# A change to a kernel

A Trainium2 kernel in Tile. Each change is traced through the code before it is run; then its result is given, and at the end why.

## The inputs

From the reference program:

~~~python
D_MODEL = 1024
BATCH = 1
SEQ = 512
DEPTH = 1
HEAD_DIM = 64
DIFF_HEADS = 8
DIFF_VDIM = 2 * HEAD_DIM
NSA_HEADS = 16
NSA_GROUPS = 4
NSA_HPG = NSA_HEADS // NSA_GROUPS
CMP_BLOCK = 32
CMP_STRIDE = 16
CMP_HIDDEN = 256
SEL_BLOCK = 64
SEL_TOP = 16
WINDOW = 512
FORCED_SCORE = 1e4
D_FF = 4 * D_MODEL
ROPE_THETA = 10000.0
EPS = 1e-6
Q_BLOCK = 128
DIFF_QK = DIFF_HEADS * 2 * HEAD_DIM
DIFF_V = DIFF_HEADS * DIFF_VDIM
NSA_Q = NSA_HEADS * HEAD_DIM
NSA_KV = NSA_GROUPS * HEAD_DIM
NSA_GATE = NSA_HEADS * 3
MERGE_GATE = 2 * D_MODEL
COLUMN_SPLITS = (DIFF_QK, DIFF_QK, DIFF_V, NSA_Q, NSA_KV, NSA_KV, NSA_KV, NSA_KV, NSA_KV, NSA_KV, NSA_GATE, MERGE_GATE)
D_IN = DIFF_QK * 2 + DIFF_V + NSA_Q + 6 * NSA_KV + NSA_GATE + MERGE_GATE
DEPTH_2 = 2
N_HEADS_A = D_MODEL // HEAD_DIM
WIDTH_A = N_HEADS_A * HEAD_DIM
N_Q_HEADS_B = D_MODEL // HEAD_DIM
N_KV_HEADS_B = 4
GROUP_B = N_Q_HEADS_B // N_KV_HEADS_B
WIDTH_B = N_Q_HEADS_B * HEAD_DIM
WINDOW_2 = 128
def setup_inputs(seed=0):
    out = dict(first_inputs(seed))
    for name, value in second_inputs(seed + 1).items():
        if name != "x":
            out[name + "_2"] = value
    return out
def setup_inputs(seed=0):
    import zlib
    import numpy as np
    out = dict(_drawn_inputs(seed))
    spreads = {}
    factors = {'ln_mix_g': 3.172,
     'diff_q_norm_g': 5.131,
     'diff_k_norm_g': 6.444,
     'diff_lambda_q1': 8.0,
     'diff_lambda_k2': 3.293,
     'diff_subln_g': 5.649,
     'nsa_q_norm_g': 8.0,
     'nsa_k_norm_g': 8.0,
     'cmp_pos_k': 8.0,
     'cmp_pos_v': 3.539,
     'ln_mlp_g': 3.121,
     'norm_a_g_2': 8.0,
     'b_forget_2': 8.0,
     'qnorm_a_g_2': 8.0,
     'knorm_a_g_2': 8.0,
     'kv_norm_g_2': 8.0,
     'knorm_b_g_2': 8.0,
     'norm_b_g_2': 8.0,
     'qnorm_b_g_2': 8.0,
     'sinks_2': 55.136}
    for name, (base, spread) in spreads.items():
        noise = np.random.default_rng([zlib.crc32(name.encode()), seed]).standard_normal(out[name].shape)
        drawn = base * np.exp(spread * noise) if base else spread * noise
        out[name] = __import__('jax').numpy.asarray(drawn.astype(out[name].dtype))
    for name, factor in factors.items():
        out[name] = (out[name] * factor).astype(out[name].dtype)
    return out
~~~

## The kernel

This version passes the check below. Parts that the changes do not touch are left out, as marked.

~~~python
import math
from contextlib import ExitStack
import numpy as np
import concourse.bass as bass
import concourse.tile as tile
from concourse import mybir
from concourse._compat import with_exitstack
F32 = mybir.dt.float32
F32R = mybir.dt.float32r
I32 = mybir.dt.int32
AF = mybir.ActivationFunctionType
ALU = mybir.AluOpType
AX = mybir.AxisListType
P = 128
S = 512
D = 1024
NT = 4
EPS = 1e-6
BIG = 1e30
def _const_layout():
    off, cur = {}, 0
    for name, n in (("ident", 128), ("mc", 512), ("mcmp", 128), ("cos", 128), ("sin", 128),
                    ("cosc", 32), ("sinc", 32), ("ms", 256), ("invf", 8), ("u", 512)):
        off[name] = (cur, n)
        cur += n
    return off, cur
# ... lines 27 to 29 left out
    def put(name, a):
        o, w = off[name]
        c[:, o:o + w] = np.asarray(a, np.float32).reshape(P, w)
# ... lines 33 to 54 left out
    return c
def two_pi_parts(n=7, bits=8):
    from fractions import Fraction
    pi = Fraction(314159265358979323846264338327950288419716939937510582097494, 10 ** 59)
    rest, out = 2 * pi, []
    for _ in range(n):
        e = math.floor(math.log2(float(rest)))
        q = Fraction(2) ** (e - bits + 1)
        v = (rest // q) * q
        out.append(float(v))
        rest -= v
    return out
class Net:
    def __init__(self, ctx, tc, a, cst, out):
        self.tc, self.nc, self.a, self.out = tc, tc.nc, a, out
        nc = self.nc
        psum = bass.MemoryType.PSUM
        self.cp = ctx.enter_context(tc.tile_pool(name="cp", bufs=1))
        self.sp = ctx.enter_context(tc.tile_pool(name="sp", bufs=1))
        self.pp = ctx.enter_context(tc.tile_pool(name="pp", bufs=1, space=psum))
        self.dp = ctx.enter_context(tc.tile_pool(name="dp", bufs=1, space=bass.MemoryType.DRAM))
        self.n = 0
        self.cst_dram = cst
        self.c_off, _ = _const_layout()
        w = self.c_off["cos"][0]
        ct = self.cp.tile([P, w], F32, name="consts")
        nc.scalar.dma_start(ct, cst[:, :w])
        self.c = {k: ct[:, o:o + n] for k, (o, n) in self.c_off.items() if o < w}
        self.ident = self.c["ident"]
        self.mhalf = self.cp.tile([P, 16], F32, name="mhalf")
        nc.gpsimd.memset(self.mhalf, -0.5)
    BUFS = dict(b8=10, q4=4, wh=3, wr=2, xk=3, T3=3, T2=3, T01=3, p0=1, p1=3, st=5, nw=5, tab=3, sm=10, s16=30)
    PBUFS = dict(dn=3, s=2, tp=2, pv=1)
    def t(self, tag, shape, dt=F32):
        self.n += 1
        return self.sp.tile(shape, dt, tag=tag, name=f"{tag}_{self.n}", bufs=self.BUFS[tag])
    def ps(self, tag, shape):
        self.n += 1
        return self.pp.tile(shape, F32, tag=tag, name=f"ps{tag}_{self.n}", bufs=self.PBUFS[tag])
    def const(self, tag, first, last):
        o, (p, n) = self.c_off[first][0], self.c_off[last]
        v = self.t(tag, [P, p + n - o])
        self.nc.scalar.dma_start(v, self.cst_dram[:, o:p + n])
        return {k: v[:, a - o:a - o + m] for k, (a, m) in self.c_off.items() if o <= a <= p}
    def dram(self, name, shape):
        return self.dp.tile(shape, F32, name=name)
    def sm(self, n, dt=F32):
        return self.t("sm" if n > 16 else "s16", [P, n], dt)
    def vec(self, name, ap):
        n = ap.shape[-1]
        v = self.sm(n)
        self.nc.sync.dma_start(v, ap.partition_broadcast(P))
        return v
    def split(self, hi, lo, x):
        self.nc.scalar.copy(hi, x)
        self.nc.vector.tensor_sub(lo, x, hi.bitcast(F32))
    def split_scaled(self, hi, lo, x, s):
        self.nc.scalar.mul(hi, x, s)
        self.nc.vector.scalar_tensor_tensor(lo, x, s, hi.bitcast(F32), op0=ALU.mult, op1=ALU.subtract)
    def weights(self, w, nk, cols, gain=None, k0=0):
        nc = self.nc
        n = sum(c[1] for c in cols)
        per = 4 if n <= 256 else 3
        res = []
        k = 0
        while k < nk:
            m = min(per, nk - k)
            u = self.t("wh", [P, 2, m, n], F32R)
            hi, lo = u[:, 0], u[:, 1]
            raw = self.t("wr", [P, m, n])
            o = 0
            for c0, cn in cols:
                nc.sync.dma_start(
                    raw[:, :, o:o + cn],
                    w[(k0 + k) * P:(k0 + k + m) * P, c0:c0 + cn].rearrange("(c p) n -> p c n", p=P))
                o += cn
            if gain is None:
                nc.scalar.copy(hi, raw)
                nc.vector.tensor_sub(lo, raw, hi.bitcast(F32))
            else:
                for i in range(m):
                    g = gain[:, k0 + k + i:k0 + k + i + 1]
                    nc.scalar.mul(hi[:, i], raw[:, i], g)
                    nc.vector.scalar_tensor_tensor(lo[:, i], raw[:, i], g, hi[:, i].bitcast(F32),
                                                   op0=ALU.mult, op1=ALU.subtract)
            res.append([(hi[:, i], lo[:, i]) for i in range(m)])
            k += m
        return res
    def mm3(self, ps, left, right, start, stop):
        nc = self.nc
        (lh, ll), (rh, rl) = left, right
        nc.tensor.matmul(ps, lh, rh, start=start, stop=False)
        nc.tensor.matmul(ps, lh, rl, start=False, stop=False)
        nc.tensor.matmul(ps, ll, rh, start=False, stop=stop)
    def dense_tok(self, x, w, n, evac, single=False):
        nk = sum(len(u) for u in w)
        cut = lambda v, t: tuple(a[:, t * P:(t + 1) * P] for a in v)
        if single or n > 256:
            for t in range(NT):
                ps = self.ps("dn", [P, 1, n])
                k = 0
                for u in w:
                    for wk in u:
                        self.mm3(ps[:, 0], cut(x[k], t), wk, k == 0, k == nk - 1)
                        k += 1
                evac(ps, t, 1)
            return
        pss = [self.ps("dn", [P, 2, n]) for _ in range(2)]
        k0 = 0
        for u in w:
            last = k0 + len(u) == nk
            for t in range(NT):
                for i, wk in enumerate(u):
                    self.mm3(pss[t // 2][:, t % 2], cut(x[k0 + i], t), wk, k0 + i == 0 and t % 2 == 0,
                             last and i == len(u) - 1 and t % 2 == 1)
                if last and t % 2 == 1:
                    evac(pss[t // 2], t - 1, 2)
            k0 += len(u)
    def dense_feat(self, x, w, m, evac, halves=False):
        nk = sum(len(u) for u in w)
        cut = lambda v, j: tuple(a[:, j * P:(j + 1) * P] for a in v)
        pss = [self.ps("dn", [P, S]) for _ in range(m)]
        if halves:
            for h in range(2):
                for j in range(m):
                    k = 0
                    for u in w:
                        for wk in u:
                            self.mm3(pss[j][:, h * 256:(h + 1) * 256], cut(wk, j),
                                     tuple(v[:, h * 256:(h + 1) * 256] for v in x[k]), k == 0, k == nk - 1)
                            k += 1
                    if h == 1:
                        evac(j, pss[j])
            return
        k0 = 0
        for u in w:
            last = k0 + len(u) == nk
            for j in range(m):
                for i, wk in enumerate(u):
                    self.mm3(pss[j], cut(wk, j), x[k0 + i], k0 + i == 0, last and i == len(u) - 1)
                if last:
                    evac(j, pss[j])
            k0 += len(u)
    def rstd(self, ss, n, w, eps=None):
        nc = self.nc
        v = self.sm(w)
        if eps is None:
            nc.gpsimd.tensor_scalar(v, ss, 1.0 / n, EPS, op0=ALU.mult, op1=ALU.add)
        else:
            nc.vector.scalar_tensor_tensor(v, ss, 1.0 / n, eps, op0=ALU.mult, op1=ALU.add)
        r = self.sm(w)
        nc.gpsimd.tensor_tensor(r, v, self.mhalf[:, :w], op=ALU.pow)
        return r
    def feat_tiles(self):
        tl = [[self.t("b8", [P, 4, S], F32R) for _ in range(2)] for _ in range(2)]
        return tl, [(tl[0][k // 4][:, k % 4, :], tl[1][k // 4][:, k % 4, :]) for k in range(8)]
    def sumsq(self, x, acc):
        j = self.t("nw", [P, 512])
        n = x.shape[-1]
        self.nc.scalar.activation(j[:, :n], x, AF.Square, accum_out=acc)
# ... lines 215 to 228 left out
    def gain_row(self, ap):
        g = self.t("p0", [P, D])
        self.nc.sync.dma_start(g, ap.partition_broadcast(P))
        return g
    def rope_tab(self, gvec, scale, cos, sin, nt):
        nc = self.nc
        tab = self.t("tab", [P, 2, nt, 64]) if nt > 1 else self.cp.tile([P, 2, nt, 64], F32, name="tabc")
# ... lines 236 to 247 left out
    def head_norm(self, ps, nh):
        nc = self.nc
        v = ps.rearrange("p (h d) -> p h d", d=64)
        sq = self.t("nw", [P, nh, 64])
        nc.scalar.activation(sq.rearrange("p h d -> p (h d)"), ps, AF.Square)
        ss = self.sm(nh)
        nc.vector.tensor_reduce(ss, sq, axis=AX.X, op=ALU.add)
        return v, self.rstd(ss, 64, nh)
    def qk_rope(self, ps, tab, t0, nt, dst):
        nc = self.nc
        v, r = self.head_norm(ps.rearrange("p t n -> p (t n)"), nt * 4)
# ... lines 259 to 271 left out
        nc.vector.tensor_tensor(dst.rearrange("p t (h d) -> p t h d", d=64), y, u, op=ALU.add)
    def q_stacks(self, src, gain=None):
        nc = self.nc
        ps = self.ps("tp", [P, S])
        for t in range(NT):
            nc.tensor.transpose(ps[:, t * P:(t + 1) * P], src(t), self.ident)
        out = []
        for h in range(2):
            st = self.t("st", [P, S], F32R)
            a, b = slice(64 * h, 64 * h + 64), slice(64 - 64 * h, 128 - 64 * h)
            if gain is None:
                nc.scalar.copy(st[a], ps[a])
                nc.vector.tensor_sub(st[b], ps[a], st[a].bitcast(F32))
            else:
                nc.scalar.mul(st[a], ps[a], gain[a])
                nc.vector.scalar_tensor_tensor(st[b], ps[a], gain[a], st[a].bitcast(F32),
                                               op0=ALU.mult, op1=ALU.subtract)
            out.append(st)
        return out
    def k_stacks(self, src):
        nc = self.nc
        ps = self.ps("tp", [P, S])
        for t in range(NT):
            nc.tensor.transpose(ps[:, t * P:(t + 1) * P], src(t), self.ident)
        out = []
        for h in range(2):
            xk = self.t("xk", [P, 2, S], F32R)
            a, b = slice(64 * h, 64 * h + 64), slice(64 - 64 * h, 128 - 64 * h)
            self.split(xk[a, 0], xk[a, 1], ps[a])
            nc.sync.dma_start(xk[b].bitcast(F32), xk[a].bitcast(F32))
            out.append((xk[:, 0], xk[:, 1]))
        return out
    def etiles(self):
        e01 = self.t("T01", [P, 384])
        e2 = self.t("T2", [P, 384])
        e3 = self.t("T3", [P, 512])
        return [e01[:, 0:128], e01[:, 128:384], e2, e3]
    def scores(self, q, k, e, st, extra=None):
        nc = self.nc
        kh, kl = k
        for t in range(NT - 1, -1, -1):
# ... lines 313 to 316 left out
            nc.tensor.matmul(ps[:, :n], qt, kl[:, :n], start=False, stop=(extra is None))
            if extra is not None:
                fq, fk = extra
                nc.tensor.matmul(ps[:, :n], fq[:, t * P:(t + 1) * P], fk[:, :n], start=False, stop=True)
            nc.vector.tensor_tensor_reduce(e[t], ps[:, :n], self.c["mc"][:, S - n:], 1.0, 3e38,
                                           ALU.add, ALU.min, st[:, t:t + 1])
            nc.scalar.activation(e[t], e[t], AF.Exp, bias=st[:, t:t + 1], scale=-1.0,
                                 accum_out=st[:, 4 + t:5 + t])
    def scale_rows(self, e, r):
        for t in range(NT):
            self.nc.gpsimd.tensor_scalar(e[t], e[t], r[:, t:t + 1], 1.0, op0=ALU.mult, op1=ALU.mult)
    def p_transposed(self, e):
        nc = self.nc
        res = []
        for js in ((0,), (1,), (2, 3)):
            n = sum(4 - j for j in js) * P
            ps = self.ps("tp", [P, S])
            o = 0
            at = []
            for j in js:
                at.append((o, (4 - j) * P))
                for t in range(j, NT):
                    nc.tensor.transpose(ps[:, o:o + P], e[t][:, j * P:(j + 1) * P], self.ident)
                    o += P
            pt = self.t("p0" if js == (0,) else "p1", [P, 2, n], F32R)
            self.split(pt[:, 0], pt[:, 1], ps[:, :n])
            res += [(pt[:, 0, a:a + w], pt[:, 1, a:a + w]) for a, w in at]
        return res
    def pv(self, ov, pt, vs, start, stop):
        nc = self.nc
        for j in range(NT):
            for i in range(2):
                nc.tensor.matmul(ov[:, j * P:], vs(j), pt[j][i], start=(start and j == 0 and i == 0),
                                 stop=(stop and j == NT - 1 and i == 1))
    def o_merge(self, y, ov, h):
        nc = self.nc
        a, b = slice(64 * h, 64 * h + 64), slice(64 - 64 * h, 128 - 64 * h)
        tmp = self.t("nw", [P, S])
        nc.scalar.copy(tmp[a], ov[b])
        nc.vector.tensor_add(y[a], ov[a], tmp[a])
    def recip_rows(self, st, gate=None, extra=None):
        nc = self.nc
        r = self.sm(4)
        nc.vector.reciprocal(r, st[:, 4:8])
        if gate is not None:
            nc.vector.tensor_tensor(r, r, gate, op=ALU.mult)
        return r
    def load_x(self):
        x = self.a["x"]
        xs = []
        for i in range(2):
            xt = self.t("b8", [P, 2, D])
            for j in range(2):
                self.nc.sync.dma_start(xt[:, j], x[0, (2 * i + j) * P:(2 * i + j + 1) * P, :])
                xs.append(xt[:, j])
        return xs
    def norm_all(self, xs, g):
        tl, x = self.feat_tiles()
        for t in range(NT):
            ss = self.sm(2)
            for h in range(2):
                self.sumsq(xs[t][:, h * 512:(h + 1) * 512], ss[:, h:h + 1])
            s1 = self.sm(1)
            self.nc.vector.tensor_tensor(s1, ss[:, 0:1], ss[:, 1:2], op=ALU.add)
            self.norm_tile(tl, t, xs[t], s1, g)
        return x
    def sigm2(self, ps):
        th = self.t("nw", [P, S])
        self.nc.scalar.activation(th, ps, AF.Tanh, scale=0.5)
        return th
    def diff_setup(self):
# ... lines 388 to 399 left out
        nl = self.cp.tile([P, 1], F32, name="neglam")
# ... lines 401 to 403 left out
        sg = self.cp.tile([P, 1], F32, name="subln")
# ... lines 405 to 407 left out
    def diff_inproj(self, p):
        a = self.a
        w = a["w_in"][0]
        qk = [self.t("q4", [P, NT, 256]) for _ in range(2)]
        for i, c0 in ((1, 1024), (0, 0)):
            wt = self.weights(w, 8, [(c0 + 256 * p, 256)])
            self.dense_tok(self.h, wt, 256, lambda ps, t0, nt: self.qk_rope(
                ps, self.dtab[i], t0, nt, qk[i][:, t0:t0 + nt]))
        vs = self.t("b8", [P, NT, 2, 2, 128], F32R)
        wt = self.weights(w, 8, [(2048 + 256 * p, 256)])
        self.dense_tok(self.h, wt, 256, lambda ps, t0, nt: self.split(
            vs[:, t0:t0 + nt, :, 0, :], vs[:, t0:t0 + nt, :, 1, :],
            ps.rearrange("p t (h e) -> p t h e", e=128)))
        return qk, vs
    def diff_head(self, qk, vs, hh, dst):
# ... lines 423 to 426 left out
        for c in range(2):
            e, st = self.etiles(), self.sm(8)
            self.scores(q[c], ks[c], e, st)
            es.append(e)
            sts.append(st)
        r = self.recip_rows(sts[1])
        cf = self.sm(4)
        nc.vector.scalar_tensor_tensor(cf, sts[0][:, 4:8], self.neglam, r, op0=ALU.mult, op1=ALU.mult)
        for t in range(NT):
            nc.vector.scalar_tensor_tensor(es[0][t], es[1][t], cf[:, t:t + 1], es[0][t],
                                           op0=ALU.mult, op1=ALU.add)
        pt = self.p_transposed(es[0])
        o = self.t("nw", [P, NT, 128])
        for tp in range(2):
            po = self.ps("pv", [P, 2, 2, 128])
            for i in range(2):
                t = tp * 2 + i
                dst_ps = po[:, i].rearrange("p c e -> p (c e)")
                for j in range(t + 1):
                    rhs = vs[:, j, hh].rearrange("p c e -> p (c e)")
                    for part in range(2):
                        nc.tensor.matmul(dst_ps, pt[j][part][:, (t - j) * P:(t - j + 1) * P], rhs,
                                         start=(j == 0 and part == 0), stop=(j == t and part == 1))
            osl = o[:, tp * 2:tp * 2 + 2]
            nc.scalar.copy(osl, po[:, :, 0])
            nc.vector.tensor_add(osl, osl, po[:, :, 1])
        sq = self.t("nw", [P, NT, 128])
        nc.scalar.activation(sq, o, AF.Square)
        ss = self.sm(4)
        nc.vector.tensor_reduce(ss, sq, axis=AX.X, op=ALU.add)
        le = self.sm(4)
        nc.vector.scalar_tensor_tensor(le, sts[0][:, 4:8], EPS, sts[0][:, 4:8], op0=ALU.mult, op1=ALU.mult)
        r = self.rstd(ss, 128, 4, eps=le)
        nc.vector.tensor_tensor(o, o, r.unsqueeze(2).to_broadcast([P, NT, 128]), op=ALU.mult)
        ps = self.ps("tp", [P, S])
        for t in range(NT):
            nc.tensor.transpose(ps[:, t * P:(t + 1) * P], o[:, t], self.ident)
        self.split_scaled(dst[0], dst[1], ps, self.subln)
    def y_store(self, small=()):
        tiles = {}
        def get(k):
            if k in small:
                if k not in tiles:
                    tiles[k] = self.t("q4", [P, 1, 2, S], F32R)
                v = tiles[k][:, 0]
            else:
                if k // 2 * 2 not in tiles:
                    tiles[k // 2 * 2] = self.t("b8", [P, 2, 2, S], F32R)
                v = tiles[k // 2 * 2][:, k % 2]
            return v[:, 0], v[:, 1]
        return get
    def nsa_cmp_in(self):
# ... lines 479 to 481 left out
        for i in range(2):
            wt = self.weights(self.a["w_in"][0], 8, [(4096 + 256 * i, 256)])
            def ev(ps, t0, nt):
                s = self.t("nw", [P, nt, 256])
                nc.scalar.copy(s, ps)
                nc.sync.dma_start(
                    kc[t0 * P:(t0 + nt) * P, 256 * i:256 * i + 256].rearrange("(t p) n -> p t n", p=P), s)
            self.dense_tok(self.h, wt, 256, ev)
        self.ng = self.cp.tile([P, NT, 48], F32, name="ng")
        self.nk = [self.t("q4", [P, NT, 2, 2, 64]) for _ in range(2)]
        self.nvs = []
    def nsa_kv(self, i):
# ... lines 494 to 497 left out
        wt = self.weights(w, 8, cols)
        def ev(ps, t0, nt):
            if i == 0:
                nc.scalar.activation(ng[:, t0:t0 + nt], ps[:, :, 256:304], AF.Tanh, scale=0.5)
                nc.vector.tensor_scalar(ng[:, t0:t0 + nt], ng[:, t0:t0 + nt], 0.5, 0.5, op0=ALU.mult, op1=ALU.add)
            self.qk_rope(ps[:, :, 0:256], self.ntab[1 + i], t0, nt, [v[:, t0:t0 + nt, :, i] for v in self.nk])
        self.dense_tok(self.h, wt, sum(c[1] for c in cols), ev)
        self.nvs.append(self.v_inproj(w, c0 + 256))
    def v_inproj(self, w, c0, gain=None, x=None):
        vs = self.t("b8", [P, NT, 4, 2, 64], F32R)
        wt = self.weights(w, 8, [(c0, 256)], gain=gain)
        self.dense_tok(x or self.h, wt, 256, lambda ps, t0, nt: self.split(
            vs[:, t0:t0 + nt, :, 0, :], vs[:, t0:t0 + nt, :, 1, :],
            ps.rearrange("p t (h e) -> p t h e", e=64)))
        return vs
    def compress(self, i, pos, w1, w2):
        nc = self.nc
        kbs = []
        for half in range(2):
            kb = self.t("q4", [P, 16, 64])
            nc.gpsimd.memset(kb, 0.0)
            for g in range(4):
                src = self.kcvc[16 * half:, 256 * i + g * 64:256 * i + g * 64 + 64]
                nc.sync.dma_start(kb[g * 32:g * 32 + 31],
                                  bass.AP(src.tensor, src.offset, [[16 * 512, 31], [512, 16], [1, 64]]))
            kbs.append(kb.rearrange("p l d -> p (l d)"))
        pn = self.t("nw", [P, 128])
        nc.sync.dma_start(pn[:16], pos.rearrange("(a b) d -> a (b d)", b=2))
        pp = self.ps("tp", [P, S])
        nc.tensor.transpose(pp[:, :16], pn[:16], self.ident[:16, :16])
        pT = self.sm(16)
        nc.scalar.copy(pT, pp[:, :16])
        wt = self.weights(w1, 16, [(0, 256)])
        ps = self.ps("dn", [P, 256])
        for b in range(4):
            tp = self.ps("tp", [P, 4, P])
            for c in range(4):
                k = (b * 4 + c) % 8
                nc.tensor.transpose(tp[:, c], kbs[b // 2][:, k * P:(k + 1) * P], self.ident)
            y = self.t("nw", [P, 4, P])
            nc.vector.tensor_tensor(y, tp, pT[:, b * 4:b * 4 + 4].unsqueeze(2).to_broadcast([P, 4, P]), op=ALU.add)
            bt = self.t("p0", [P, 2, 4, P], F32R)
            self.split(bt[:, 0], bt[:, 1], y)
            for c in range(4):
                self.mm3(ps, (bt[:, 0, c], bt[:, 1, c]), wt[b][c], b == 0 and c == 0, b == 3 and c == 3)
        u = self.t("nw", [P, 256])
        nc.scalar.activation(u, ps, AF.Square)
        nc.vector.tensor_scalar(u, u, 0.044715, 1.0, op0=ALU.mult, op1=ALU.add)
        nc.vector.tensor_tensor(u, u, ps, op=ALU.mult)
        nc.scalar.activation(u, u, AF.Tanh, scale=math.sqrt(2.0 / math.pi))
        nc.vector.scalar_tensor_tensor(u, u, 1.0, ps, op0=ALU.add, op1=ALU.mult)
        nc.vector.tensor_scalar(u, u, 0.5, None, op0=ALU.mult)
        tp = self.ps("tp", [P, 2, P])
        for c in range(2):
            nc.tensor.transpose(tp[:, c], u[:, c * P:(c + 1) * P], self.ident)
        w2r = self.t("nw", [P, 2, 64])
        nc.sync.dma_start(w2r, w2.rearrange("(c p) d -> p c d", p=P))
        w2s = self.t("nw", [P, 2, 2, 64], F32R)
        self.split(w2s[:, 0], w2s[:, 1], w2r)
        return tp, w2s
    def compress_k(self):
        nc, a = self.nc, self.a
        tp, w2s = self.compress(0, a["cmp_pos_k"][0], a["cmp_k_w1"][0], a["cmp_k_w2"][0])
        hs = self.t("nw", [P, 2, 2, P], F32R)
        self.split(hs[:, 0], hs[:, 1], tp)
        ps = self.ps("dn", [P, 64])
        for k in range(2):
            self.mm3(ps, (hs[:, 0, k], hs[:, 1, k]), (w2s[:, 0, k], w2s[:, 1, k]), k == 0, k == 1)
        v, r = self.head_norm(ps, 1)
        y = self.t("nw", [P, 64])
        nc.vector.tensor_scalar(y, ps, r, None, op0=ALU.mult)
        u = self.t("nw", [P, 64])
        tab = self.ntabc
        nc.vector.tensor_tensor(u[:, 0:32], y[:, 32:64], tab[:, 1, 0, 0:32], op=ALU.mult)
        nc.vector.tensor_tensor(u[:, 32:64], y[:, 0:32], tab[:, 1, 0, 32:64], op=ALU.mult)
        nc.vector.tensor_tensor(y, y, tab[:, 0, 0], op=ALU.mult)
        nc.vector.tensor_tensor(y, y, u, op=ALU.add)
        kps = self.ps("tp", [P, P])
        nc.tensor.transpose(kps[:64], y, self.ident)
        kc = self.cp.tile([P, 2, P], F32R, name="kcmp")
# ... lines 578 to 580 left out
    def compress_v(self):
        nc, a = self.nc, self.a
        tp, w2s = self.compress(1, a["cmp_pos_v"][0], a["cmp_v_w1"][0], a["cmp_v_w2"][0])
        vc = self.cp.tile([P, 4, 2, 64], F32R, name="vcmp")
        ps = self.ps("dn", [P, 4, 64])
        hv = tp.rearrange("p c (g n) -> p c g n", n=32)
        hr = [self.t("q4", [P, 2, 4, 4, 32], F32R) for _ in range(2)]
        for c in range(2):
            src = hv[:, c].unsqueeze(2).to_broadcast([P, 4, 4, 32])
            self.split(hr[0][:, c], hr[1][:, c], src)
        for g in range(4):
            for k in range(2):
                self.mm3(ps[:, g], tuple(v[:, k, g].rearrange("p a b -> p (a b)") for v in hr),
                         (w2s[:, 0, k], w2s[:, 1, k]), k == 0, k == 1)
        self.split(vc[:, :, 0], vc[:, :, 1], ps)
        self.vcmp = vc
    def nsa_q(self, g):
        nq = self.t("q4", [P, NT, 256])
        wt = self.weights(self.a["w_in"][0], 8, [(3072 + 256 * g, 256)])
        self.dense_tok(self.h, wt, 256, lambda ps, t0, nt: self.qk_rope(
            ps, self.ntab[0], t0, nt, nq[:, t0:t0 + nt]))
        return nq
    def nsa_group(self, g, nq, ystore):
        nc = self.nc
        qs = []
        for p in range(2):
            qs += self.q_stacks(lambda t: nq[:, t, p * 128:(p + 1) * 128])
        sc = self.ps("s", [P, NT, 4, 32])
        for hh in range(4):
            for t in range(NT):
                qt = qs[hh][:, t * P:(t + 1) * P]
                for i in range(2):
                    nc.tensor.matmul(sc[:, t, hh], qt, self.kcmp[:, i, g * 32:(g + 1) * 32],
                                     start=(i == 0), stop=(i == 1))
        tt = self.t("nw", [P, NT, 4, 32])
        mb = self.c["mcmp"].rearrange("p (t n) -> p t n", n=32).unsqueeze(2).to_broadcast([P, NT, 4, 32])
        nc.vector.tensor_tensor(tt, sc, mb, op=ALU.add)
        t3 = tt.rearrange("p t h n -> p (t h) n")
        mt = self.sm(16)
        nc.vector.tensor_reduce(mt, t3, axis=AX.X, op=ALU.min)
        nc.vector.tensor_scalar(mt, mt, BIG * 0.1, None, op0=ALU.min)
        bc = lambda v: v.unsqueeze(2).to_broadcast([P, 16, 32])
        nc.vector.tensor_tensor(t3, t3, bc(mt), op=ALU.subtract)
        nc.scalar.activation(t3, t3, AF.Exp, scale=-1.0)
        l = self.sm(16)
        nc.vector.tensor_reduce(l, t3, axis=AX.X, op=ALU.add)
        nc.vector.tensor_scalar(l, l, 1e-30, None, op0=ALU.max)
        nc.vector.reciprocal(l, l)
        gv = self.ng.rearrange("p t (h c) -> p t h c", c=3)
        nc.vector.tensor_tensor(l.rearrange("p (t h) -> p t h", h=4), l.rearrange("p (t h) -> p t h", h=4),
                                gv[:, :, 4 * g:4 * g + 4, 0], op=ALU.mult)
        nc.vector.tensor_tensor(t3, t3, bc(l), op=ALU.mult)
        tp = self.ps("tp", [P, S])
        for t in range(NT):
            nc.tensor.transpose(tp[:, t * P:(t + 1) * P], tt[:, t].rearrange("p h n -> p (h n)"), self.ident)
        pc = self.t("xk", [P, 2, S], F32R)
        self.split(pc[:, 0], pc[:, 1], tp)
        ks = self.k_stacks(lambda t: self.nk[g // 2][:, t, g % 2].rearrange("p b d -> p (b d)"))
        for p in range(2):
            y = self.t("nw", [P, S])
            for h in range(2):
                hh = 2 * p + h
                pts = []
                for b in range(2):
                    e, st = self.etiles(), self.sm(8)
                    self.scores(qs[hh], ks[b], e, st)
                    r = self.recip_rows(st, gate=gv[:, :, 4 * g + hh, 1 + b])
                    self.scale_rows(e, r)
                    pts.append(self.p_transposed(e))
                ov = self.ps("pv", [P, S])
                rows = slice(32 * hh, 32 * hh + 32)
                vcg = self.vcmp[rows, g].rearrange("p c d -> p (c d)")
                for i in range(2):
                    nc.tensor.matmul(ov, vcg, pc[rows, i], start=(i == 0), stop=False)
                for b in range(2):
                    self.pv(ov, pts[b], lambda j: self.nvs[b][:, j, g].rearrange("p c d -> p (c d)"),
                            False, b == 1)
                self.o_merge(y, ov, h)
            hi, lo = ystore(2 * g + p)
            self.split(hi, lo, y)
    def block1_mix(self):
        nc, a = self.nc, self.a
# ... lines 663 to 699 left out
            def ev_p(j, ps):
                s = self.t("nw", [P, S])
                nc.scalar.copy(s, ps)
                nc.sync.dma_start(pd[2 * c + j], s)
            self.dense_feat(ydl, wp, 2, ev_p)
        def gate(i, c):
            wg = self.weights(a["w_in"][0], 8, [(5680 + 1024 * i + 256 * c, 256)])
            self.dense_feat(self.h, wg, 2, lambda j, ps: nc.sync.dma_start(ths[i][2 * c + j], self.sigm2(ps)))
# ... lines 708 to 718 left out
            def ev(j, ps):
                k = 2 * c + j
                th = [self.t("nw", [P, S]) for _ in range(2)]
                for i in range(2):
                    nc.sync.dma_start(th[i], ths[i][k])
                pr = self.t("nw", [P, S])
                nc.sync.dma_start(pr, pd[k])
                nc.vector.scalar_tensor_tensor(pr, th[0], 1.0, pr, op0=ALU.add, op1=ALU.mult)
                nc.vector.scalar_tensor_tensor(th[1], th[1], 1.0, ps, op0=ALU.add, op1=ALU.mult)
                th = th[1]
                nc.vector.tensor_tensor(th, th, pr, op=ALU.add)
                self.split_scaled(mt[k][0], mt[k][1], th, 0.5)
# ... lines 731 to 741 left out
            def ev(ps, t0, nt):
                x = xt[t0 // 2][:, t0 % 2:t0 % 2 + nt, 256 * c:256 * c + 256]
                nc.vector.tensor_add(x, x, ps)
                for i in range(nt):
                    t = t0 + i
                    self.sumsq(x[:, i], ss[:, t * 4 + c:t * 4 + c + 1])
                    if c == 3:
                        s1 = self.sm(1)
                        nc.vector.tensor_reduce(s1, ss[:, t * 4:t * 4 + 4], axis=AX.X, op=ALU.add)
                        evac_last(t, xt[t // 2][:, t % 2], s1)
# ... lines 752 to 760 left out
                def ev(j, ps):
                    hi, lo = act(2 * c + j)
                    r = self.t("nw", [P, S])
                    nc.scalar.activation(r, ps, AF.Relu)
                    nc.vector.tensor_tensor(r, r, ps, op=ALU.mult)
                    self.split(hi, lo, r)
# ... lines 767 to 770 left out
                def ev(ps, t0, nt):
                    x = xt[t0 // 2][:, t0 % 2:t0 % 2 + nt, 256 * c:256 * c + 256]
                    nc.vector.tensor_add(x, x, ps)
                    if qt < 3:
                        return
                    for i in range(nt):
                        t = t0 + i
                        self.sumsq(x[:, i], ss[:, t * 4 + c:t * 4 + c + 1])
                        if c == 3:
                            s1 = self.sm(1)
                            nc.vector.tensor_reduce(s1, ss[:, t * 4:t * 4 + 4], axis=AX.X, op=ALU.add)
                            evac_last(t, xt[t // 2][:, t % 2], s1)
# ... lines 783 to 792 left out
            def ev(ps, t0, nt):
                if f:
                    nc.vector.tensor_tensor(fl[:, t0], ps[:, 0, 256:272], self.bf, op=ALU.add)
                if nt == 1:
                    src = ps[:, 0, 0:256]
                else:
                    src = ps.rearrange("p t n -> p (t n)")
                v, r = self.head_norm(src, nt * 4)
                nc.vector.tensor_tensor(qk[i][:, t0:t0 + nt].rearrange("p t (h d) -> p (t h) d", d=64), v,
                                        r.unsqueeze(2).to_broadcast([P, nt * 4, 64]), op=ALU.mult)
# ... lines 803 to 806 left out
    def fox_decay(self, fl):
# ... lines 808 to 810 left out
        W = 64
# ... lines 812 to 819 left out
        d = self.sm(W)
        nc.vector.scalar_tensor_tensor(d, u1, -1.0, e, op0=ALU.add, op1=ALU.subtract)
        nc.vector.reciprocal(u1, u1)
        nc.vector.tensor_tensor(d, d, u1, op=ALU.mult)
        nc.vector.tensor_tensor(ln, ln, d, op=ALU.subtract)
        nc.vector.scalar_tensor_tensor(ln, x, 0.0, ln, op0=ALU.min, op1=ALU.subtract)
        lf = ln.rearrange("p (t h) -> p t h", h=16)
        ps = self.ps("tp", [P, S])
# ... lines 828 to 831 left out
        cc = self.t("nw", [P, S])
        nc.scalar.copy(cc[:16], ps[:16])
        one = self.t("nw", [P, S])
        nc.vector.memset(one[:16], 1.0)
        for i in range(3):
            nc.sync.dma_start(dq[:, i], one[:16])
            nc.sync.dma_start(dk[:, 3 + i], one[:16])
            part = self.t("nw", [P, S], F32R)
            nc.scalar.copy(part[:16], cc[:16])
            pf = part.bitcast(F32)
            nc.sync.dma_start(dk[:, i], pf[:16])
            neg = self.t("nw", [P, S], F32R)
            nc.scalar.mul(neg[:16], pf[:16], -1.0)
            nc.sync.dma_start(dq[:, 3 + i], neg[:16].bitcast(F32))
            if i < 2:
                nc.vector.tensor_sub(cc[:16], cc[:16], pf[:16])
        self.foxq, self.foxk = dq, dk
    def fox_group(self, gi, qk, vs, ystore):
        nc, a = self.nc, self.a
        fq = self.t("st", [P, S], F32R)
        fk = self.t("st", [P, S], F32R)
        for b in range(4):
            nc.sync.dma_start(fq[32 * b:32 * b + 6].bitcast(F32), self.foxq[4 * gi + b])
            nc.sync.dma_start(fk[32 * b:32 * b + 6].bitcast(F32), self.foxk[4 * gi + b])
        sg = self.gate_chunks(self.h, a["w_in_a_2"][0], 3088 + 256 * gi)
        for p in range(2):
            qs = self.q_stacks(lambda t: qk[0][:, t, p * 128:(p + 1) * 128], gain=self.gqk)
            ks = self.k_stacks(lambda t: qk[1][:, t, p * 128:(p + 1) * 128])
            y = self.t("nw", [P, S])
            for h in range(2):
                hh = 2 * p + h
                e, st = self.etiles(), self.sm(8)
                rows = slice(32 * hh, 32 * hh + 6)
                self.scores(qs[h], ks[h], e, st, extra=(fq[rows], fk[rows]))
                self.scale_rows(e, self.recip_rows(st))
                pt = self.p_transposed(e)
                ov = self.ps("pv", [P, S])
                self.pv(ov, pt, lambda j: vs[:, j, hh].rearrange("p c d -> p (c d)"), True, True)
                self.o_merge(y, ov, h)
            nc.vector.tensor_tensor(y, y, sg[p], op=ALU.mult)
            hi, lo = ystore(2 * gi + p)
            self.split_scaled(hi, lo, y, 0.5)
    def gate_chunks(self, x, w, c0, gain=None):
        nc = self.nc
        wt = self.weights(w, 8, [(c0, 256)], gain=gain)
        res = []
        def ev(j, ps):
            g = self.t("st", [P, S])
            nc.scalar.activation(g, ps, AF.Tanh, scale=0.5)
            nc.vector.scalar_tensor_tensor(g, g, 1.0, ps, op0=ALU.add, op1=ALU.mult)
            res.append(g)
        self.dense_feat(x, wt, 2, ev)
        return res
    def fox(self):
        nc, a = self.nc, self.a
        self.bf = self.vec("bforget", a["b_forget_2"][0])
        gq = self.cp.tile([P, 2], F32, name="foxg")
# ... lines 889 to 891 left out
        gqk = self.cp.tile([P, 1], F32, name="foxgqk")
        nc.vector.scalar_tensor_tensor(gqk, gq[:, 0:1], -0.125, gq[:, 1:2], op0=ALU.mult, op1=ALU.mult)
        self.gqk = gqk
        fl = self.cp.tile([P, NT, 16], F32, name="fl")
# ... lines 896 to 903 left out
    def rope2_setup(self):
# ... lines 905 to 909 left out
        W = 32
# ... lines 911 to 932 left out
        res = []
        for nme, gsrc, sc in (("q", a["qnorm_b_g_2"][0], -0.125), ("k", a["knorm_b_g_2"], 1.0)):
# ... lines 935 to 944 left out
            res.append((tc_, ts_))
        self.tab2 = res
    def qk_rope2(self, ps, tab, t0, nt, dst):
        nc = self.nc
        v, r = self.head_norm(ps.rearrange("p t n -> p (t n)"), nt * 4)
        y = self.t("nw", [P, nt, 4, 64])
        nc.vector.tensor_tensor(y.rearrange("p t h d -> p (t h) d"), v,
                                r.unsqueeze(2).to_broadcast([P, nt * 4, 64]), op=ALU.mult)
        bc = lambda tb, lo, hi: tb[:, t0:t0 + nt, lo:hi].unsqueeze(2).to_broadcast([P, nt, 4, hi - lo])
        u = self.t("nw", [P, nt, 4, 16])
        nc.vector.tensor_tensor(u[:, :, :, 0:8], y[:, :, :, 8:16], bc(tab[1], 0, 8), op=ALU.mult)
        nc.vector.tensor_tensor(u[:, :, :, 8:16], y[:, :, :, 0:8], bc(tab[1], 8, 16), op=ALU.mult)
        d = dst.rearrange("p t (h d) -> p t h d", d=64)
        nc.vector.tensor_tensor(d, y, bc(tab[0], 0, 64), op=ALU.mult)
        nc.vector.tensor_tensor(d[:, :, :, 0:16], d[:, :, :, 0:16], u, op=ALU.add)
    def swa_setup(self):
        nc, a = self.nc, self.a
        self.c.update(self.const("tab", "ms", "invf"))
        self.rope2_setup()
        self.sink = self.vec("sinks", a["sinks_2"][0])
        self.nsink = self.cp.tile([P, 16], F32, name="nsink")
        nc.vector.tensor_scalar(self.nsink, self.sink, -1.0, None, op0=ALU.mult)
        gk = self.cp.tile([P, 8], F32, name="gkv")
        nc.sync.dma_start(gk, a["kv_norm_g_2"].rearrange("(c p) -> p c", p=P))
        gb = self.cp.tile([P, 8], F32, name="gb")
        nc.sync.dma_start(gb, a["norm_b_g_2"][0].rearrange("(c p) -> p c", p=P))
        self.gkv, self.gb = gk, gb
    def swa_group(self, gi, q, kk, vs, ystore):
        nc, a = self.nc, self.a
        if gi % 2 == 0:
            self.swk = self.k_stacks(lambda t: kk[:, t, gi * 64:gi * 64 + 128])
        kh, kl = self.swk[gi % 2]
        sg = self.gate_chunks(self.h, a["w_in_b_2"][0], 1024 + 256 * gi, gain=self.gb)
        vsf = lambda j: vs[:, j, gi].rearrange("p c d -> p (c d)")
        for p in range(2):
            qs = self.q_stacks(lambda t: q[:, t, p * 128:(p + 1) * 128])
            y = self.t("nw", [P, S])
            for h in range(2):
                hd = 4 * gi + 2 * p + h
                e3 = self.t("T3", [P, 2, 256])
                e2 = self.t("T2", [P, 384])
                e = [e2[:, 0:128], e2[:, 128:384], e3[:, 0], e3[:, 1]]
                st = self.sm(8)
                for t in range(NT):
                    k0 = max(0, t - 1) * P
                    n = (t + 1) * P - k0
                    ps = self.ps("s", [P, S])
                    qt = qs[h][:, t * P:(t + 1) * P]
                    nc.tensor.matmul(ps[:, :n], qt, kh[:, k0:k0 + n], start=True, stop=False)
                    nc.tensor.matmul(ps[:, :n], qt, kl[:, k0:k0 + n], start=False, stop=True)
                    nc.vector.tensor_tensor_reduce(e[t], ps[:, :n], self.c["ms"][:, 256 - n:], 1.0,
                                                   self.nsink[:, hd:hd + 1], ALU.add, ALU.min, st[:, t:t + 1])
                    nc.scalar.activation(e[t], e[t], AF.Exp, bias=st[:, t:t + 1], scale=-1.0,
                                         accum_out=st[:, 4 + t:5 + t])
# ... lines 999 to 1005 left out
                for js in ((0, 1), (2, 3)):
                    n = sum(2 if j < 3 else 1 for j in js) * P
                    ps = self.ps("tp", [P, S])
                    o = 0
                    at = []
                    for j in js:
                        w = 0
                        for t in (j, j + 1):
                            if t < NT:
                                src = e[t][:, 0:128] if t == j + 1 or t == 0 else e[t][:, 128:256]
                                nc.tensor.transpose(ps[:, o + w:o + w + P], src, self.ident)
                                w += P
# ... lines 1018 to 1035 left out
        wt = self.weights(a["w_kv_2"], 8, [(0, 256)], gain=self.gkv)
# ... lines 1037 to 1040 left out
        def inq(gi):
            q = self.t("q4", [P, NT, 256])
            wt = self.weights(a["w_in_b_2"][0], 8, [(256 * gi, 256)], gain=self.gb)
            self.dense_tok(self.h, wt, 256, lambda ps, t0, nt: self.qk_rope2(
                ps, self.tab2[0], t0, nt, q[:, t0:t0 + nt]))
            return q
# ... lines 1047 to 1052 left out
    def run(self):
# ... lines 1054 to 1061 left out
        st2 = {}
        def last(t, x, ss):
            if not st2:
                st2["f"] = self.feat_tiles()
            nc.sync.dma_start(xd[t * P:(t + 1) * P, :], x)
            self.norm_tile(st2["f"][0], t, x, ss, g2)
# ... lines 1068 to 1071 left out
        def last3(t, x, ss):
            if not st3:
                st3["f"] = self.feat_tiles()
            self.norm_tile(st3["f"][0], t, x, ss, None)
        self.swa_setup()
        xd2 = self.dram("xmid2", [S, D])
        def last3b(t, x, ss):
            nc.sync.dma_start(xd2[t * P:(t + 1) * P, :], x)
            last3(t, x, ss)
# ... lines 1081 to 1084 left out
    def final(self, yl, xd2):
        nc, a = self.nc, self.a
        xt = [self.t("b8", [P, 2, D]) for _ in range(2)]
        for i in range(2):
            for j in range(2):
                nc.sync.dma_start(xt[i][:, j], xd2[(2 * i + j) * P:(2 * i + j + 1) * P, :])
        for c in range(4):
            wt = self.weights(a["w_out_b_2"][0], 8, [(256 * c, 256)])
            def ev(ps, t0, nt):
                x = xt[t0 // 2][:, t0 % 2:t0 % 2 + nt, 256 * c:256 * c + 256]
                nc.vector.tensor_add(x, x, ps)
                nc.sync.dma_start(
                    self.out[0, t0 * P:(t0 + nt) * P, 256 * c:256 * c + 256].rearrange("(t p) n -> p t n", p=P), x)
            self.dense_tok(yl, wt, 256, ev)
@with_exitstack
def tile_net(ctx, tc, args, cst, out):
    Net(ctx, tc, args, cst, out).run()
def kernel(**inputs):
    import concourse.bacc as bacc
    from concourse.bass_utils import run_bass_kernel_spmd
    nc = bacc.Bacc("TRN2", target_bir_lowering=False, num_devices=1)
    arrays, args = {}, {}
    for name, v in inputs.items():
        v = np.ascontiguousarray(v)
        arrays[f"in_{name}_dram"] = v
        args[name] = nc.dram_tensor(f"in_{name}_dram", v.shape, mybir.dt.from_np(v.dtype), kind="ExternalInput").ap()
    c = make_consts()
    arrays["in_consts_dram"] = c
    cst = nc.dram_tensor("in_consts_dram", c.shape, F32, kind="ExternalInput").ap()
    out = nc.dram_tensor("out_0_dram", (1, S, D), F32, kind="ExternalOutput").ap()
    with tile.TileContext(nc) as tc:
        tile_net(tc, args, cst, out)
    r = run_bass_kernel_spmd(nc, [arrays], core_ids=[0])
    return r.results[0]["out_0_dram"]
~~~

## The check

Each version is built for the chip and then run in the instruction-level simulator with its race detector on. The run must end, and the outputs must be finite and agree with the reference within bounds. A version can fail by a data race, a semaphore race, a deadlock, NaN or inf, wrong values, a read of memory that it has not written, or a refusal by the build. The simulator fills memory that was never written with NaN and refuses most reads of bytes that still belong to an earlier tile. Tile gives a tile its slot at its first write; tiles of one tag take their slots in the order in which the code first writes them, while other ready work may be reordered; a deadlock over slots is found when the kernel is built.

## Change 1, to the kernel above

~~~diff
--- before.py
+++ after.py
@@ -64,6 +64,7 @@
         out.append(float(v))
         rest -= v
     return out
+TCKW = dict(schedule_with_timeline_sim=True)
 class Net:
     def __init__(self, ctx, tc, a, cst, out):
         self.tc, self.nc, self.a, self.out = tc, tc.nc, a, out
@@ -83,7 +84,7 @@
         self.ident = self.c["ident"]
         self.mhalf = self.cp.tile([P, 16], F32, name="mhalf")
         nc.gpsimd.memset(self.mhalf, -0.5)
-    BUFS = dict(b8=10, q4=4, wh=3, wr=2, xk=3, T3=3, T2=3, T01=3, p0=1, p1=3, st=5, nw=5, tab=3, sm=10, s16=30)
+    BUFS = dict(b8=10, q4=4, wh=5, wr=2, xk=3, T3=3, T2=3, T01=3, p0=1, p1=3, st=6, nw=4, oy=3, tab=3, sm=8, s16=30)
     PBUFS = dict(dn=3, s=2, tp=2, pv=1)
     def t(self, tag, shape, dt=F32):
         self.n += 1
@@ -116,11 +117,8 @@
         n = sum(c[1] for c in cols)
         per = 4 if n <= 256 else 3
         res = []
-        k = 0
-        while k < nk:
+        for k in range(0, nk, per):
             m = min(per, nk - k)
-            u = self.t("wh", [P, 2, m, n], F32R)
-            hi, lo = u[:, 0], u[:, 1]
             raw = self.t("wr", [P, m, n])
             o = 0
             for c0, cn in cols:
@@ -128,17 +126,18 @@
                     raw[:, :, o:o + cn],
                     w[(k0 + k) * P:(k0 + k + m) * P, c0:c0 + cn].rearrange("(c p) n -> p c n", p=P))
                 o += cn
-            if gain is None:
-                nc.scalar.copy(hi, raw)
-                nc.vector.tensor_sub(lo, raw, hi.bitcast(F32))
-            else:
-                for i in range(m):
-                    g = gain[:, k0 + k + i:k0 + k + i + 1]
-                    nc.scalar.mul(hi[:, i], raw[:, i], g)
-                    nc.vector.scalar_tensor_tensor(lo[:, i], raw[:, i], g, hi[:, i].bitcast(F32),
-                                                   op0=ALU.mult, op1=ALU.subtract)
-            res.append([(hi[:, i], lo[:, i]) for i in range(m)])
-            k += m
+            step = 2 if n <= 256 else 1
+            for i0 in range(0, m, step):
+                i1 = min(i0 + step, m)
+                u = self.t("wh", [P, 2, i1 - i0, n], F32R)
+                hi, lo, r = u[:, 0], u[:, 1], raw[:, i0:i1]
+                if gain is None:
+                    self.split(hi, lo, r)
+                else:
+                    for i in range(i1 - i0):
+                        g = gain[:, k0 + k + i0 + i:k0 + k + i0 + i + 1]
+                        self.split_scaled(hi[:, i], lo[:, i], r[:, i], g)
+                res.append([(hi[:, i], lo[:, i]) for i in range(i1 - i0)])
         return res
     def mm3(self, ps, left, right, start, stop):
         nc = self.nc
@@ -149,7 +148,7 @@
     def dense_tok(self, x, w, n, evac, single=False):
         nk = sum(len(u) for u in w)
         cut = lambda v, t: tuple(a[:, t * P:(t + 1) * P] for a in v)
-        if single or n > 256:
+        if single:
             for t in range(NT):
                 ps = self.ps("dn", [P, 1, n])
                 k = 0
@@ -159,16 +158,17 @@
                         k += 1
                 evac(ps, t, 1)
             return
-        pss = [self.ps("dn", [P, 2, n]) for _ in range(2)]
+        per = 2 if n <= 256 else 1
+        pss = [self.ps("dn" if i < 3 else "s", [P, per, n]) for i in range(NT // per)]
         k0 = 0
         for u in w:
             last = k0 + len(u) == nk
             for t in range(NT):
                 for i, wk in enumerate(u):
-                    self.mm3(pss[t // 2][:, t % 2], cut(x[k0 + i], t), wk, k0 + i == 0 and t % 2 == 0,
-                             last and i == len(u) - 1 and t % 2 == 1)
-                if last and t % 2 == 1:
-                    evac(pss[t // 2], t - 1, 2)
+                    self.mm3(pss[t // per][:, t % per], cut(x[k0 + i], t), wk, k0 + i == 0 and t % per == 0,
+                             last and i == len(u) - 1 and t % per == per - 1)
+                if last and t % per == per - 1:
+                    evac(pss[t // per], t - per + 1, per)
             k0 += len(u)
     def dense_feat(self, x, w, m, evac, halves=False):
         nk = sum(len(u) for u in w)
@@ -351,9 +351,8 @@
     def o_merge(self, y, ov, h):
         nc = self.nc
         a, b = slice(64 * h, 64 * h + 64), slice(64 - 64 * h, 128 - 64 * h)
-        tmp = self.t("nw", [P, S])
-        nc.scalar.copy(tmp[a], ov[b])
-        nc.vector.tensor_add(y[a], ov[a], tmp[a])
+        nc.scalar.copy(y[a], ov[b])
+        nc.vector.tensor_add(y[a], y[a], ov[a])
     def recip_rows(self, st, gate=None, extra=None):
         nc = self.nc
         r = self.sm(4)
@@ -436,7 +435,7 @@
             nc.vector.scalar_tensor_tensor(es[0][t], es[1][t], cf[:, t:t + 1], es[0][t],
                                            op0=ALU.mult, op1=ALU.add)
         pt = self.p_transposed(es[0])
-        o = self.t("nw", [P, NT, 128])
+        o = self.t("oy", [P, NT, 128])
         for tp in range(2):
             po = self.ps("pv", [P, 2, 2, 128])
             for i in range(2):
@@ -450,7 +449,7 @@
             osl = o[:, tp * 2:tp * 2 + 2]
             nc.scalar.copy(osl, po[:, :, 0])
             nc.vector.tensor_add(osl, osl, po[:, :, 1])
-        sq = self.t("nw", [P, NT, 128])
+        sq = self.t("oy", [P, NT, 128])
         nc.scalar.activation(sq, o, AF.Square)
         ss = self.sm(4)
         nc.vector.tensor_reduce(ss, sq, axis=AX.X, op=ALU.add)
@@ -539,7 +538,7 @@
             bt = self.t("p0", [P, 2, 4, P], F32R)
             self.split(bt[:, 0], bt[:, 1], y)
             for c in range(4):
-                self.mm3(ps, (bt[:, 0, c], bt[:, 1, c]), wt[b][c], b == 0 and c == 0, b == 3 and c == 3)
+                self.mm3(ps, (bt[:, 0, c], bt[:, 1, c]), wt[2 * b + c // 2][c % 2], b == 0 and c == 0, b == 3 and c == 3)
         u = self.t("nw", [P, 256])
         nc.scalar.activation(u, ps, AF.Square)
         nc.vector.tensor_scalar(u, u, 0.044715, 1.0, op0=ALU.mult, op1=ALU.add)
@@ -612,7 +611,7 @@
                 for i in range(2):
                     nc.tensor.matmul(sc[:, t, hh], qt, self.kcmp[:, i, g * 32:(g + 1) * 32],
                                      start=(i == 0), stop=(i == 1))
-        tt = self.t("nw", [P, NT, 4, 32])
+        tt = self.t("oy", [P, NT, 4, 32])
         mb = self.c["mcmp"].rearrange("p (t n) -> p t n", n=32).unsqueeze(2).to_broadcast([P, NT, 4, 32])
         nc.vector.tensor_tensor(tt, sc, mb, op=ALU.add)
         t3 = tt.rearrange("p t h n -> p (t h) n")
@@ -637,7 +636,7 @@
         self.split(pc[:, 0], pc[:, 1], tp)
         ks = self.k_stacks(lambda t: self.nk[g // 2][:, t, g % 2].rearrange("p b d -> p (b d)"))
         for p in range(2):
-            y = self.t("nw", [P, S])
+            y = self.t("oy", [P, S])
             for h in range(2):
                 hh = 2 * p + h
                 pts = []
@@ -848,8 +847,8 @@
         self.foxq, self.foxk = dq, dk
     def fox_group(self, gi, qk, vs, ystore):
         nc, a = self.nc, self.a
-        fq = self.t("st", [P, S], F32R)
-        fk = self.t("st", [P, S], F32R)
+        fq = self.t("tab", [P, S], F32R)
+        fk = self.t("tab", [P, S], F32R)
         for b in range(4):
             nc.sync.dma_start(fq[32 * b:32 * b + 6].bitcast(F32), self.foxq[4 * gi + b])
             nc.sync.dma_start(fk[32 * b:32 * b + 6].bitcast(F32), self.foxk[4 * gi + b])
@@ -857,7 +856,7 @@
         for p in range(2):
             qs = self.q_stacks(lambda t: qk[0][:, t, p * 128:(p + 1) * 128], gain=self.gqk)
             ks = self.k_stacks(lambda t: qk[1][:, t, p * 128:(p + 1) * 128])
-            y = self.t("nw", [P, S])
+            y = self.t("oy", [P, S])
             for h in range(2):
                 hh = 2 * p + h
                 e, st = self.etiles(), self.sm(8)
@@ -978,7 +977,7 @@
         vsf = lambda j: vs[:, j, gi].rearrange("p c d -> p (c d)")
         for p in range(2):
             qs = self.q_stacks(lambda t: q[:, t, p * 128:(p + 1) * 128])
-            y = self.t("nw", [P, S])
+            y = self.t("oy", [P, S])
             for h in range(2):
                 hd = 4 * gi + 2 * p + h
                 e3 = self.t("T3", [P, 2, 256])
@@ -1112,7 +1111,7 @@
     arrays["in_consts_dram"] = c
     cst = nc.dram_tensor("in_consts_dram", c.shape, F32, kind="ExternalInput").ap()
     out = nc.dram_tensor("out_0_dram", (1, S, D), F32, kind="ExternalOutput").ap()
-    with tile.TileContext(nc) as tc:
+    with tile.TileContext(nc, **TCKW) as tc:
         tile_net(tc, args, cst, out)
     r = run_bass_kernel_spmd(nc, [arrays], core_ids=[0])
     return r.results[0]["out_0_dram"]
~~~

### Trace

1. Hunks, in order.
 - `TCKW = dict(schedule_with_timeline_sim=True)` is passed to `TileContext` at the end.
 - `BUFS`: wh 3→5, st 5→6, nw 5→4, oy=3 new, sm 10→8. `PBUFS` is unchanged.
 - `weights`: `raw` is still up to 4 (or 3) row blocks; `wh` tiles now hold 2 blocks (n<=256) or 1 block.
 - `dense_tok`: n>256 leaves the one-token-tile path and uses four PSUM tiles, three "dn" and one "s".
 - `o_merge`: no `tmp`; the copy goes to `y[a]`.
 - `diff_head`: `o`, `sq` in oy. `compress`: `wt[2 * b + c // 2][c % 2]`.
 - `nsa_group`: `tt`, `y` in oy. `fox_group`: `fq`, `fk` in tab, `y` in oy. `swa_group`: `y` in oy.

2. Space, in bytes per partition.
 - b8 10×8192=81920; q4 4×4096=16384; wh 5×4096=20480; wr 2×4096=8192; xk 3×4096=12288.
 - T3 6144; T2 4608; T01 4608; p0 4096; p1 3×3072=9216; st 12288; nw 8192; oy 6144; tab 6144; sm 8×256=2048; s16 30×64=1920. The sum is 204672.
 - The `cp` tiles printed: consts 768×4=3072, mhalf 64, tabc 512, neglam and subln 64 padded, ng 768, kcmp 1024, vcmp 2048, foxg and foxgqk 64, fl 256, nsink 64, gkv and gb 64. The sum is 8000.
 - The total is 212672. The Trainium skill's SBUF page gives about 208 KiB usable after the DMA scratch, so at most a few hundred bytes remain.
 - The growth is 1536: wh −4096, st +2048, nw −2048, oy +6144, sm −512. Further `cp` tiles could hide in omitted lines; none is printed. The printed total fits, narrowly.

3. `weights`, n=256, nk=8. k=0: raw blocks 0..3; i0=0 makes a unit of blocks 0,1; i0=2 makes blocks 2,3. k=4: blocks 4,5 and 6,7. Four units result.
 - `u` is [P,2,2,256] = 4096 bytes. `hi` is u[:,0], shape [P,2,256], and `r = raw[:, i0:i1]` matches.
 - Gain column: `k0 + k + i0 + i`; for the last block, 0+4+2+1=7. The calls in `split_scaled` are the removed ones.
 - n=304: per=3, step=1. k=0 gives units 0,1,2; k=3 gives 3,4,5; k=6 has m=2 and gives 6,7. Eight units of 2432 bytes.

4. Do eight units on five slots deadlock? Units 0..4 take slots, and unit 5 needs unit 0 released. `for u in w:` is the outer loop of `dense_tok`; unit 0's last reader is t=3 of the first trip. Those matmuls need only unit 0, `x` and the four PSUM tiles. So unit 5 gets its slot, and likewise 6 and 7. raw 2 waits on raw 0, which is free after units 0..2 are split.
 - Had the old route remained for n=304, t=0 would read all eight units while unit 0 was held until t=3, a cycle with five slots. The new condition `if single:` takes that width off the route.
 - Can a caller pass `single=True` with n>256? `fox_inproj` and `nsa_kv` are partly left out; the printed `nsa_kv` call passes none. The old test already covered n>256 without the flag, so nothing printed shows it. At n=256, `single` needs four units of five.
 - `dense_feat(halves=True)` also needs every unit for both halves: four at n=256, within five. The normal route walks units outermost.

5. `dense_tok` arithmetic. n=256: per=2, NT//per=2 tiles, both "dn". Start is at k=0 on t=0 and t=2; t=1's first matmul has start False in the same bank. The Trainium skill's PSUM page says the first start clears the bits of the whole bank, so the t=1 columns overwrite on first contact and then add. t=0's start precedes t=1 in the same unit and no later start hits that bank. Stop falls at t odd, and evac gets (t−1, 2).
 - n=304: per=1, four tiles, three "dn" and `"s"` for i=3. Each [P,1,304] is 1216 bytes, one bank. `t % 1 == 0` always, so start is at k=0 for every tile, and they lie in different banks, so no start clears another group's bits. Stop is at k=7, t each; evac(pss[t], t, 1).
 - The evac bodies at nt=1: `ps[:, :, 256:304]` into `ng[:, t0:t0+1]`, and in fox `fl[:, t0]` with `ps[:, 0, 256:272]`. nt is 1 as those lines need.

6. Can the "s" borrowing hang? "s" has 2 slots, 8 banks in all: 3+2+2+1. The other "s" users are `sc` and the score tiles; each is drained by vector reads written beside it. At the first write of pss[3], earlier "s" tiles wait only on earlier program work, and pss[3] is drained by its evac. The four evacs each use nw tiles in order (sq, then y and u in partly omitted code), and each finishes without the next evac. No cycle appears.

7. `compress`: nk=16 gives 16/4 raw tiles and 8 units of 2. For b=0: c=0,1 use wt[0][0],[1]; c=2,3 use wt[1]. b=2, c=3: wt[5][1], block 11 = 4b+c. b=3, c=3: wt[7][1], block 15. Units are consumed in order, so five slots stream.

8. `o_merge`. Who writes `y[a]` before the add reads it? `nc.scalar.copy(y[a], ov[b])` does, all 64 rows and 512 columns. `tensor_add(y[a], y[a], ov[a])` has one SBUF and one PSUM input, which the one-PSUM-input limit permits, and output equal to input elementwise. The add reads y, so it follows the copy, and both reads of the ov bank are thus apart. h=0 fills rows 0..63, h=1 rows 64..127; all rows exist before `split`. The tail of `swa_group` is left out.

9. nw=4: how many are needed together? `fox_decay` is the tightest: `cc` and `one` live across the loop, plus `part` and `neg`: exactly 4. On i=1, `part` needs a slot; `part` of i=0 is freed after its DMA, the `neg` mul and `tensor_sub`, all earlier code. It progresses. The mix `ev` has th0, th1, pr: 3. `compress` ends with u, w2r, w2s: 3; `compress_k` has w2s and hs, which are free after the mm3 calls.

10. oy=3. `diff_head` holds o and sq: 2. `nsa_group`: tt is released after its four transposes, before y; y for p=0 ends at its split. fox and swa hold one y per p. Three slots suffice.

11. tab in fox. `fq`, `fk` are [P,512], 2048 bytes, the tag's size. Earlier tab tiles are the rope tables, whose readers belong to block 1. Group 1's fq takes the third slot, and its fk waits for group 0's fq, whose last reader is the scores of p=1, h=1: earlier code. `swa_setup` also takes tab slots that it keeps; it is printed after `last3`. The call of `fox` is in omitted lines of `run`, so its place before `swa_setup` is not shown, though `swa_setup` stands before `last3b`, whose job is to feed the next norm. Only rows 32b..32b+5 are written and only `fq[rows]` is read.
 - st now needs sg 2 and qs 2 against 6.

12. sm=8: users are widths above 16, such as in `fox_decay` (W=64), `rope2_setup` (W=32) and 64-wide `vec` rows. The printed fox part shows e, u1, ln, d live: 4. The rest is left out and is not counted.

13. The scheduling keyword: the Trainium skill does not say what it does; Tile still derives waits from accesses, so the order may change but dependencies stand.

14. Weighing. No printed line yields a fault. The riskiest new access is the eight wh units on five slots at n>256; it closes with `for u in w:` outside `for t in range(NT)`. What remains open is the narrow space margin, sm=8 in unseen lines, and the altered schedule. The forecast is that the version is expected to pass, with a slot deadlock as the likelier way to fail.

Verdict before the run: it passes the check (chance of passing: 73 in 100).

### Result

The version passed the check.

## Why change 1 passed

A near version deadlocked:

~~~text
DeadlockException: Deadlock detected!
Tile st_1975_12490 (needed by I-12491, InstActivation from kernel.py::287) is waiting for a slot of tag 'st' of pool 'sp' (bufs=4); all of that tag's slots are held by st_1964_12409, st_1965_12410, st_1972_12467, st_1973_12482.
Tile wh_2086_13070 (needed by I-13073, InstTensorCopy from kernel.py::133) is waiting for a slot of tag 'wh' of pool 'sp' (bufs=3); all of that tag's slots are held by wh_2069_12938, wh_2071_12943, wh_2084_13065.
Tile psdn_2074_12949 (needed by I-12974, InstMatmult from kernel.py::147) is waiting for a slot of tag 'dn' of pool 'pp' (bufs=3); all of that tag's slots are held by psdn_2059_12822, psdn_2060_12823, psdn_2073_12948.
[cut]
~~~

From that version to this one (the hunks that bear on the fault; 6 others are left out):

~~~diff
--- before.py
+++ after.py
@@ -85,5 +85,5 @@
         self.mhalf = self.cp.tile([P, 16], F32, name="mhalf")
         nc.gpsimd.memset(self.mhalf, -0.5)
-    BUFS = dict(b8=10, q4=4, wh=3, wr=2, xk=3, T3=3, T2=3, T01=3, p0=1, p1=3, st=4, nw=4, oy=3, tab=3, sm=8, s16=30)
+    BUFS = dict(b8=10, q4=4, wh=5, wr=2, xk=3, T3=3, T2=3, T01=3, p0=1, p1=3, st=6, nw=4, oy=3, tab=3, sm=8, s16=30)
     PBUFS = dict(dn=3, s=2, tp=2, pv=1)
     def t(self, tag, shape, dt=F32):
@@ -849,6 +848,6 @@
     def fox_group(self, gi, qk, vs, ystore):
         nc, a = self.nc, self.a
-        fq = self.t("st", [P, S], F32R)
-        fk = self.t("st", [P, S], F32R)
+        fq = self.t("tab", [P, S], F32R)
+        fk = self.t("tab", [P, S], F32R)
         for b in range(4):
             nc.sync.dma_start(fq[32 * b:32 * b + 6].bitcast(F32), self.foxq[4 * gi + b])
~~~

The tightest place is `fox_group`. Its `sg` tiles come from `gate_chunks` under tag "st" and live until the `y` multiplies, `sg[0]` until that of p=0 and `sg[1]` until that of p=1. `fq` and `fk` live until the last `scores` call. `q_stacks` must then write two more "st" tiles, the first of them before any of these four can be released.

In the near version `fq` and `fk` were also `self.t("st", ...)`, with st=4. The message shows exactly this. Counting the names made in `fox_group`, `st_1964` and `st_1965` are `fq` and `fk`. Two weight pairs and two PSUM tiles follow, and then `st_1972` and `st_1973` are the two gates. `st_1975` is the first q stack, one "tp" tile later. All four slots are held by tiles whose last readers come after it, so no release can happen. The rule comes from the message: a tile waits while every slot of its tag is held. The waits on `wh_2086` and `psdn_2074` carry later names and are likely downstream.

Here `fq = self.t("tab", [P, S], F32R)` moves both out, so "st" holds two gates and two q stacks against st=6. The kernel before the change kept `fq` and `fk` in "st" with st=5. Four were held and one slot was left for the q stacks to take in turn.

On a chip. No chip run of this version is shown, and a pass in the simulator leaves that open.

The trace in hindsight. The forecast was right. Step 11 decided it: "st now needs sg 2 and qs 2 against 6" is the count the near version's message bears out, 4 of 6, where the near version had 4 held of 4 before the first q stack. The closing step put the main risk on the "wh" units, while the slots that close the near version's cycle are in "st". Step 2's printed total recounts to 204672 + 8000 = 212672, and the pass settles that the build accepts the space, hidden tiles included. It also settles that step 12's `sm` count suffices and that the place of the `fox` call in step 11 does no harm, both resting on left-out lines, and step 13's keyword, for this build only.

To carry over. When slot counts or tags change, list for each tag the tiles that stay live across a helper's call because their last readers need what the helper writes, and check that at least one slot is left for the first tile the helper writes, as in `fox_group` with `sg`, `fq`, `fk` and `q_stacks`.
